# A change to a kernel

A Trainium2 kernel in raw Bass. Each change is traced through the code before it is run; then its result is given, and at the end why.

## The inputs

From the reference program:

~~~python
D_MODEL = 1024
BATCH = 1
SEQ = 512
DEPTH = 1
DEC_BATCH = 8
DEC_SEQ = 1
PAST_LEN = 2048
PAGE_SIZE = 128
HEAD_DIM = 64
MIX_WIDTH = D_MODEL
SGU_GROUPS = (MIX_WIDTH // 2) // HEAD_DIM
ATT_HEADS = (MIX_WIDTH // 2) // HEAD_DIM
SGU_WIDTH = SGU_GROUPS * HEAD_DIM
ATT_WIDTH = ATT_HEADS * HEAD_DIM
PROJ_COLS = 2 * SGU_WIDTH + 3 * ATT_WIDTH
CHUNK = 128
BLOCK = 128
DILATED_PATTERNS = ((128, 1), (512, 4), (2048, 16))
MAX_WINDOW = 2048
ROPE_THETA = 10000.0
N_EXPERT_GROUPS = 4
EXPERTS_PER_GROUP = 8
N_EXPERTS = N_EXPERT_GROUPS * EXPERTS_PER_GROUP
EXPERT_TOP_K = 2
D_EXPERT = 128
EPS = 1e-6
kernel_name = "hybrid_sgu_dilated_attn_hmoe_step"
_drawn_inputs = setup_inputs
def setup_inputs(seed: int = 0) -> dict:
    key = jax.random.key(seed)
    ks = jax.random.split(key, 20)
    f32 = jnp.float32
    nrm = lambda k, shape, scale: jax.random.normal(k, shape, f32) * scale
    buf = min(MAX_WINDOW, PAST_LEN)
    return {
        "x_prompt": nrm(ks[0], (BATCH, SEQ, D_MODEL), 1.0),
        "x_sample": nrm(ks[1], (DEC_BATCH, DEC_SEQ, D_MODEL), 1.0),
        "cache_win_k": nrm(ks[2], (DEPTH, DEC_BATCH, buf, ATT_HEADS, HEAD_DIM), 1.0),
        "cache_win_v": nrm(ks[3], (DEPTH, DEC_BATCH, buf, ATT_HEADS, HEAD_DIM), 1.0),
        "ln1_g": 1.0 + nrm(ks[4], (DEPTH, D_MODEL), 0.02),
        "w_in": nrm(ks[5], (DEPTH, D_MODEL, PROJ_COLS), D_MODEL ** -0.5),
        "sgu_norm_g": 1.0 + nrm(ks[6], (DEPTH, SGU_GROUPS, HEAD_DIM), 0.02),
        "sgu_w": nrm(ks[7], (DEPTH, SGU_GROUPS, CHUNK, CHUNK), CHUNK ** -0.5),
        "sgu_b": 1.0 + nrm(ks[8], (DEPTH, SGU_GROUPS, CHUNK), 0.02),
        "w_out": nrm(ks[9], (DEPTH, MIX_WIDTH, D_MODEL), MIX_WIDTH ** -0.5),
        "ln2_g": 1.0 + nrm(ks[10], (DEPTH, D_MODEL), 0.02),
        "w_router_group": nrm(ks[11], (DEPTH, D_MODEL, N_EXPERT_GROUPS), D_MODEL ** -0.5),
        "b_router_group": nrm(ks[12], (DEPTH, N_EXPERT_GROUPS), 0.01),
        "w_router_expert": nrm(ks[13], (DEPTH, D_MODEL, N_EXPERTS), D_MODEL ** -0.5),
        "b_router_expert": nrm(ks[14], (DEPTH, N_EXPERTS), 0.01),
        "w_gate": nrm(ks[15], (DEPTH, N_EXPERTS, D_MODEL, D_EXPERT), D_MODEL ** -0.5),
        "w_up": nrm(ks[16], (DEPTH, N_EXPERTS, D_MODEL, D_EXPERT), D_MODEL ** -0.5),
        "w_down": nrm(ks[17], (DEPTH, N_EXPERTS, D_EXPERT, D_MODEL), D_EXPERT ** -0.5),
        "lnf_g": 1.0 + nrm(ks[18], (D_MODEL,), 0.02),
    }
def setup_inputs(seed=0):
    import zlib
    import numpy as np
    out = dict(_drawn_inputs(seed))
    spreads = {}
    factors = {'sgu_norm_g': 2.786, 'ln2_g': 2.704, 'b_router_expert': 5.683, 'lnf_g': 2.908}
    for name, (base, spread) in spreads.items():
        noise = np.random.default_rng([zlib.crc32(name.encode()), seed]).standard_normal(out[name].shape)
        drawn = base * np.exp(spread * noise) if base else spread * noise
        out[name] = __import__('jax').numpy.asarray(drawn.astype(out[name].dtype))
    for name, factor in factors.items():
        out[name] = (out[name] * factor).astype(out[name].dtype)
    return out
~~~

## The kernel

This version passes the check below. Parts that the changes do not touch are left out, as marked.

~~~python
from contextlib import ExitStack
import numpy as np
import concourse.bass as bass
from concourse import mybir
F32 = mybir.dt.float32
I32 = mybir.dt.int32
F16 = mybir.dt.float16
ALU = mybir.AluOpType
ACT = mybir.ActivationFunctionType
AX = mybir.AxisListType.X
P = 128
D = 1024
KD = D // P
SEQ = 512
NS = 8
NT = SEQ // P + 1
HEADS, HD = 8, 64
W = HEADS * HD
PAST = 2048
DILATIONS = (1, 4, 16)
NPAT = len(DILATIONS)
NG, EPG = 4, 8
NE = NG * EPG
# ... lines 24 to 30 left out
EPS = 1e-6
SCALE = HD ** -0.5
NEG = -1e30
H_UP, W_UP = 16.0, 64.0
# ... lines 35 to 45 left out
C_GCODE = C_M100 + EPG
# ... lines 47 to 52 left out
def rows_of(t):
    return P if t < NT - 1 else NS
def constants():
# ... lines 56 to 76 left out
    c[:, C_GCODE:C_GCODE + NT * NG] = np.tile(np.arange(NG) - 100, NT)
# ... lines 78 to 97 left out
UNIT = {u: n for n, u in enumerate(UNITS)}
# ... lines 99 to 104 left out
TURNS = [("h", 2 * t + c) for t in range(NT) for c in range(2)]
# ... lines 106 to 108 left out
TURN_BANK = [n % 2 for n in range(TURNS.index(("sgu", 0)))] + [1] * (NT - 1)
TURN_BANK += [n % 2 for n in range(len(TURNS) - len(TURN_BANK))]
TURN = {u: n for n, u in enumerate(TURNS)}
# ... lines 112 to 117 left out
TWOS = [(i, c) for i in range(4) for c in range(HEADS // 2)]
# ... lines 119 to 121 left out
for _b, _rest in enumerate(([("u", 0)], [("u", 1)], [("u", 2)], [("u", 3.0)], [("u", 3.5), ("mix", 0), ("mix", 1)],
                            [("mix", 2), ("mix", 3), ("u", 4.0)], [("u", 4.5)], [])):
    FILL += [("pv", _b, part) for part in range(NPAT)]
    for _kind, _t in _rest:
        FILL += [(_kind, int(_t), part) for part in range(1 if _kind == "mix" else KD)
# ... lines 127 to 129 left out
def finished_in(n):
    return [(kind, t) for kind, t, part in fill_of(n) if kind == "mix" or kind != "pv" and part == KD - 1]
# ... lines 132 to 139 left out
def build(nc, x_prompt, x_sample, cache_k, cache_v, ln1_g, w_in, sgu_g, sgu_wt, sgu_w, sgu_bt, sgu_b,
          w_out, ln2_g, w_router, b_router, w_gate, w_up, w_down, lnf_g, const,
          y_prompt, y_sample, k_prompt, v_prompt, k_sample, v_sample, sgu_v_sample):
    h2_dram = nc.dram_tensor("h2_rows", (ROWS, D), F32, kind="Internal").ap()
    q_dram = nc.dram_tensor("sample_q", (NS, W), F32, kind="Internal").ap()
    y2_dram = nc.dram_tensor("expert_rows", (2 * ROWS, D), F32, kind="Internal").ap()
    with ExitStack() as ctx:
        def sb(name, shape, dt=F32):
            return ctx.enter_context(nc.sbuf_tensor(name, shape, dt))
        def sem(name):
            return ctx.enter_context(nc.semaphore(name))
        x = sb("x", [P, NT, D])
        hflat = sb("tokens_split", [P, KD * (SEQ + NS)])
        wflat = sb("weights_split", [P, 2 * KD * W])
        mid = sb("middle", [P, 4096 + 3072 + KD * P + 512])
        gain = sb("gain", [P, D])
        big = sb("big", [P, 4 * 6144])
        ident = sb("ident", [P, P])
        ones = sb("ones", [P, P], F16)
        half_consts = sb("half_consts", [P, 2, P], F16)
        ltri = sb("ltri", [P, P])
        iota = sb("iota", [P, TOTAL])
# ... lines 162 to 167 stand in the diff
        stat = sb("stat", [P, 72])
        epsc = sb("epsc", [P, 1])
        flag = sb("flag", [P, 1], I32)
        def cut(base, at, *shape):
            n = int(np.prod(shape))
            v = base[:, at:at + n]
            if len(shape) == 2:
                return v.rearrange("p (a b) -> p a b", a=shape[0])
# ... lines 176 to 179 left out
        h2T, gv = cut(mid, 7168, KD, P), mid[:, 8192:8704]
        before_h, iota_h = half_consts[:, 0, :], half_consts[:, 1, :]
        m100 = small[:, 0:EPG]
        gcode = small[:, EPG:EPG + NT * NG].rearrange("p (t g) -> p t g", t=NT)
        o = EPG + NT * NG
# ... lines 185 to 205 left out
        hbuf = cut(big, 15872, 2, D)
# ... lines 207 to 214 left out
        hT = hflat[:, :].bitcast(F16).rearrange("p (a k n) -> p a k n", a=2, k=KD)
        wg = wflat[:, :].bitcast(F16).rearrange("p (s a k n) -> p s a k n", s=2, a=2, k=KD)
# ... lines 217 to 222 left out
        places = [ew[:, slot] for slot in range(4)] + [once, sixth]
        yrow = cut(wflat, 6144, 2, D)
        xg = cut(hflat, 0, 2, D)
        xT = cut(hflat, 2048, 2, KD, P)
        s_sb = cut(att, 0, 2, 512)
        p_sb = cut(att, 1024, 2, 512)
        pt_sb = cut(att, 2048, 2, 512)
        qb = cut(att, 3072, 2, 512)
# ... lines 231 to 236 stand in the diff
        at = [0]
        def route(*shape):
            n = int(np.prod(shape))
            v = cut(att, at[0], *shape)
            at[0] += n
            return v
        onehot_p = route(NT * P).bitcast(F16).rearrange("p (a b) -> p a b", a=2 * NT)
# ... lines 244 to 248 left out
        L = route(NT, NG + NE)
        gmax, gsum, gp = route(NT), route(NT), route(NT)
        ge = route(NT, NG)
        gpick = route(NT, NG)
        gidx = route(NT)
        lmul = route(NT, NE)
# ... lines 255 to 261 left out
        O = route(NT * NE).bitcast(F16).rearrange("p (a e) -> p a e", a=2 * NT)
        OX = route(2 * NT, NE)
# ... lines 264 to 271 left out
        banks = [ctx.enter_context(nc.psum_tensor(f"bank{i}", [P, 512], F32)) for i in range(8)]
        acc, tp, sbk, ptb, ovb = banks[0:2], banks[2:4], banks[4:6], banks[6], banks[7]
        fin = ptb[:, 512 - 4 * NS:512]
        x_in = [sem(f"x_in{t}") for t in range(NT)]
        gain_in = sem("gain_in")
        ident_in, rope_in, mask_in, consts_in, gv_in, wt_in, wt_mask = [
            sem(n) for n in ("ident_in", "rope_in", "mask_in", "consts_in", "gv_in", "wt_in", "wt_masked")]
        w_loaded = [[sem(f"w_piece{i}_in_{place}") for i in range(PIECES)] for place in "ab"]
        kq_in = [sem(f"keys_and_q_in{i}") for i in range(2)]
        q_stored = sem("q_stored")
        v_in = [sem(f"v_in{i}") for i in range(2)]
        squares, h_ready = sem("squares"), sem("h_ready")
        tp_ready, tp_free_a, tp_free_d = sem("tp_ready"), sem("tp_free_scalar"), sem("tp_free_vector")
        turn_high, w_high, w_split, fin_high = sem("turn_high"), sem("w_high"), sem("w_split"), sem("fin_high")
        va_sum, va_root = sem("va_sum"), sem("va_root")
        acc_ready, free_d, free_a = sem("acc_ready"), sem("acc_free_vector"), sem("acc_free_scalar")
        q_ready, k_ready = sem("q_ready"), sem("k_ready")
        s_ready, masked_s, exp_done, p_scaled, p_turned, pt_copied, pv_done, att_high, att_low = [
            sem(n) for n in ("s_ready", "masked_s", "exp_done", "p_scaled", "p_turned", "pt_copied", "pv_done",
                             "att_high", "att_low")]
        ones_set, eps_set, rooted = sem("ones_set"), sem("eps_set"), sem("rooted")
        prods, sums = sem("prods"), sem("sums")
        self_s, st_ready, sall_ready, sexp, sp_ready, stb_ready, ptm_zeroed, ptm_ready, sample_pv, heads_masked, fin_ready, fin_copied, v_high, v_split = [
            sem(n) for n in ("self_s", "st_ready", "sall_ready", "sexp", "sp_ready", "stb_ready", "ptm_zeroed", "ptm_ready",
# ... lines 296 to 301 stand in the diff
        picks, ranks, onehots, tabs, tab_ready, flag_ready, cnt_ready = [
            sem(n) for n in ("picks", "ranks", "onehots", "tabs", "tab_ready", "flag_ready", "cnt_ready")]
        zeroed = sem("zeroed")
        gu_in = [sem(f"gate_up_in{i}") for i in range(SLOTS)]
        down_in = [sem(f"down_in{i}") for i in range(SLOTS)]
        gidx_copied, sidx_copied = sem("gidx_copied"), sem("sidx_copied")
        x_landed = [sem(f"x_landed{i}") for i in range(2)]
        y_landed = [sem(f"y_landed{i}") for i in range(2)]
        turned, xt_a, xt_d, gu_done, silu_done, hid_done, hid_turned, hid_copied, down_done, y_a, y_d = [
            sem(n) for n in ("turned", "x_copied_scalar", "x_copied_vector", "gate_up_done", "silu_done", "hid_done",
                             "hid_turned", "hid_copied", "down_done", "y_copied_scalar", "y_copied_vector")]
        out_k, out_v, out_s, y_out = sem("out_k"), sem("out_v"), sem("out_s"), sem("y_out")
        rows_in = [sem(f"rows_in{t}") for t in range(NT)]
        mixed, sq3, y_ready = sem("mixed"), sem("sq3"), sem("y_ready")
# ... lines 316 to 319 left out
        gate_v = [w[0].rearrange("e (p k) f -> p e (k f)", k=KD) for w in (w_gate, w_up)]
# ... lines 321 to 327 left out
        def left(eng, unit):
            scalar, count = evacuated(UNIT[unit])
            eng.wait_ge(free_a if scalar else free_d, count)
        def wait_turned_out(eng, unit):
            split, count = turned_out(TURN[unit])
            eng.wait_ge(tp_free_d if split else tp_free_a, count)
# ... lines 334 to 339 left out
        def _(sp):
            sp.dma_start(x[:, 0, :], xp[0]).then_inc(x_in[0], 16)
            sp.dma_start(x[:, 1, :], xp[1]).then_inc(x_in[1], 16)
            def load_w(n):
                if n == 4:
                    sp.wait_ge(self_s, 1)
                    sp.wait_ge(tp_ready, TURN[("k", NT - 2)] + 1)
                    sp.wait_ge(out_k, 32)
                elif n >= 1:
                    sp.wait_ge(w_split, PIECES * n)
                if n < 5:
                    at = GROUP_AT[W_ORDER[n]]
                    src = w_in_v[:, :, at:at + W]
                else:
                    src = w_out_v[:, :, (n - 5) * W:(n - 4) * W]
                for i, dst in enumerate(pieces(n)):
                    sp.dma_start(dst, src[:, 2 * i:2 * i + 2, :]).then_inc(w_loaded[n // 4][i], 16)
            def load_k(b):
                if b >= 2:
                    sp.wait_ge(prods, b - 1)
                for p_, dil in enumerate(DILATIONS):
                    src = cache_k[0, b, PAST - P * dil:PAST:dil].rearrange("j h d -> j (h d)")
                    sp.dma_start(kring[:, b % 2, p_, :], src).then_inc(kq_in[b % 2], 16)
            def load_q(b):
                sp.dma_start(qb[:, b % 2, :], q_dram[b].partition_broadcast(P)).then_inc(kq_in[b % 2], 16)
            def load_v(b):
                if b >= 2:
                    sp.wait_ge(v_split, b - 1)
                for p_, dil in enumerate(DILATIONS):
                    src = cache_v[0, b, PAST - P * dil:PAST:dil].rearrange("j h d -> j (h d)")
                    sp.dma_start(vr[:, b % 2, p_, :], src).then_inc(v_in[b % 2], 16)
# ... lines 371 to 374 left out
            sp.dma_start(cos[:, :, :], const[:, C_ROPE:C_ROPE + NT * HD].rearrange("p (t n) -> p t n", t=NT)).then_inc(rope_in, 16)
            sp.dma_start(sin[:, :, :], const[:, C_ROPE + NT * HD:C_LTRI].rearrange("p (t n) -> p t n", t=NT)).then_inc(rope_in, 16)
            load_k(0)
            load_w(1)
            load_k(1)
            sp.dma_start(gvb, sgu_g.partition_broadcast(P)).then_inc(gv_in, 16)
            sp.dma_start(mask, const[:, C_MASK:C_MASK + 4 * P]).then_inc(mask_in, 16)
# ... lines 382 to 388 stand in the diff
            sp.dma_start(b0[:, :], sgu_b.partition_broadcast(NS)).then_inc(consts_in, 16)
            load_w(2)
            sp.wait_ge(q_ready, NT)
            sp.dma_start(q_dram, qs[0:NS]).then_inc(q_stored, 16)
            sp.wait_ge(q_stored, 16)
            load_q(0)
            load_q(1)
# ... lines 396 to 424 left out
            sp.wait_ge(tp_ready, TURN[("sgu", NT - 1)] + 1)
# ... lines 426 to 428 left out
            sp.wait_ge(h2w[0], 16)
            whole(1)
            sp.wait_ge(out_v, 32)
            sp.wait_ge(h2w[1], 16)
# ... lines 433 to 436 left out
            for t in range(NT):
                sp.wait_ge(h2w[t], 16)
            sp.wait_ge(r_done, NT)
# ... lines 440 to 462 left out
            rows = big[:, 0:2 * NT * D].rearrange("p (t k n) -> p t k n", t=NT, k=2)
            for t in LAST_ORDER:
                n = rows_of(t)
                for k in range(2):
                    at = k * ROWS + t * P
                    sp.dma_start(rows[0:n, t, k], y2_dram[at:at + n, :]).then_inc(rows_in[t], 16)
            for i, t in enumerate(LAST_ORDER):
                sp.wait_ge(y_ready, i + 1)
                sp.dma_start(yp[t] if t < NT - 1 else ys, x[0:rows_of(t), t, :]).then_inc(y_out, 16)
            sp.wait_ge(y_out, 16 * NT)
        @block.gpsimd
        def _(pool):
            nc.gpsimd.memset(epsc[:], EPS).then_inc(eps_set, 1)
# ... lines 476 to 478 left out
            for b in range(NS):
# ... lines 480 to 486 left out
                nc.gpsimd.tensor_tensor(
                    prod[:, :, :], kring[:, b % 2],
                    qb[:, b % 2, :].unsqueeze(1).to_broadcast([P, NPAT, W]), ALU.mult).then_inc(prods, 1)
# ... lines 490 to 499 left out
            for t in range(NT):
                pool.wait_ge(h2_ready, t + 1)
                pool.dma_start(h2_dram[t * P:t * P + rows_of(t), :], h2n[0:rows_of(t), t % 2, :]).then_inc(h2w[t], 16)
# ... lines 503 to 505 left out
            for t in range(NT):
                pool.wait_ge(h2w[t], 16)
# ... lines 508 to 551 left out
        def _(act):
            act.dma_start(gain[:, :], ln1_g.partition_broadcast(P)).then_inc(gain_in, 16)
            act.dma_start(ident[:, :], const[:, C_IDENT:C_IDENT + P]).then_inc(ident_in, 16)
            def turn(unit, dst):
                n = TURN[unit]
                m = dst.shape[-1]
                act.wait_ge(tp_ready, n + 1)
                src = tp[TURN_BANK[n]][:, 0:4 * m].rearrange("p (c m) -> p c m", c=4)
                nc.scalar.activation(dst, src, ACT.Copy).then_inc(tp_free_a, 1)
            def turn_split(unit, dst):
                n = TURN[unit]
                m = dst.shape[-1]
                act.wait_ge(tp_ready, n + 1)
                src = tp[TURN_BANK[n]][:, 0:4 * m].rearrange("p (c m) -> p c m", c=4)
                nc.scalar.activation(dst, src, ACT.Copy, scale=H_UP).then_inc(turn_high, 1)
            def split_high(n, i):
# ... lines 568 to 570 left out
                nc.scalar.activation(wg[:, n % 2, 0, 2 * i:2 * i + 2, :], pieces(n)[i], ACT.Copy,
                                     scale=W_UP).then_inc(w_high, 1)
            def cols(t):
                return slice(t * P, t * P + rows_of(t))
            def root(sem_, count, v):
                act.wait_ge(sem_, count)
                nc.scalar.activation(v, v, ACT.Sqrt, bias=epsc[0:v.shape[0], :]).then_inc(rooted, 1)
            act.wait_ge(eps_set, 1)
            def square(t):
                act.wait_ge(x_in[t], 16)
                if t >= 2:
                    act.wait_ge(tp_ready, 2 * (t - 1))
                n = rows_of(t)
                nc.scalar.activation(hbuf[0:n, t % 2, :], x[0:n, t, :], ACT.Square, scale=D ** -0.5,
                                     accum_out=stat[0:n, t:t + 1]).then_inc(squares, 1)
# ... lines 586 to 606 left out
            def copy_unit(unit, dst):
                n = UNIT[unit]
                act.wait_ge(acc_ready, n + 1)
                nc.scalar.activation(dst, acc[n % 2][0:dst.shape[0], 0:W], ACT.Copy, scale=UNDO).then_inc(free_a, 1)
# ... lines 611 to 613 left out
            def va(t):
                n, rows = UNIT[("va", t)], rows_of(t)
# ... lines 616 to 620 left out
                nc.scalar.activation(sqt[0:rows], z, ACT.Square, scale=UNDO * HD ** -0.5).then_inc(free_a, 1)
                act.wait_ge(va_sum, t + 1)
                r8 = stat[0:rows, 48:56]
                nc.scalar.activation(r8, r8, ACT.Sqrt, bias=epsc[0:rows, :]).then_inc(va_root, 1)
# ... lines 625 to 628 left out
            def exps(n):
# ... lines 630 to 633 left out
                nc.scalar.activation(p_sb[:, n % 2, 0:width], s_sb[:, n % 2, 0:width], ACT.Exp, scale=-1.0,
                                     bias=negm[:, n:n + 1], accum_out=den[:, n:n + 1]).then_inc(exp_done, 1)
            def copy_pt(n):
                width = P * (TASKS[n][0] + 1)
                act.wait_ge(p_turned, n + 1)
                if n >= 2:
                    act.wait_ge(pv_done, n // 2)
                nc.scalar.activation(pt_sb[:, n % 2, 0:width], ptb[:, 0:width], ACT.Copy).then_inc(pt_copied, 1)
            def high_v(b):
# ... lines 643 to 645 left out
                if b >= 1:
                    act.wait_ge(sample_pv, b)
                nc.scalar.activation(vsplit[:, 0], vr[:, b % 2], ACT.Copy, scale=V_UP).then_inc(v_high, 1)
            def high_att(t):
                act.wait_ge(pv_done, 4 * (t + 1))
                nc.scalar.activation(attT[:, 0, :, cols(t)], ovb[:, :].rearrange("p (c m) -> p c m", c=4), ACT.Copy,
                                     scale=H_UP).then_inc(att_high, 1)
# ... lines 653 to 657 left out
            for n in range(len(TASKS)):
# ... lines 659 to 663 left out
                for kind, t in finished_in(n):
                    if kind != "mix":
                        copy_unit((kind, t), (vv if kind == "v" else uu)[0:rows_of(t), t, :])
# ... lines 667 to 672 left out
                if n == 5:
                    act.wait_ge(sall_ready, 1)
                    nc.scalar.activation(sall, sall, ACT.Exp, bias=stat[0:64, 11:12],
                                         accum_out=stat[0:64, 12:13]).then_inc(sexp, 1)
            high_att(NT - 2)
            act.wait_ge(fin_ready, 1)
            nc.scalar.activation(hT[:, 0, 4:8, cols(NT - 1)], fin.rearrange("p (c b) -> p c b", c=4),
                                 ACT.Copy, scale=H_UP * UNDO_PV).then_inc(fin_high, 1)
            turn_head("sgu", NT - 1)
            for i in range(PIECES):
# ... lines 683 to 708 stand in the diff
            nc.scalar.activation(ex, ex, ACT.Exp).then_inc(eexp, 1)
            act.wait_ge(h2_ready, NT)
            act.dma_start(gain[:, :], lnf_g.partition_broadcast(P)).then_inc(gain_in, 16)
            def copy_x(n, b):
                act.wait_ge(turned, n + 1)
                nc.scalar.activation(xT[:, b, 0:4, :], sbk[0][:, :].rearrange("p (k c) -> p k c", k=4),
                                     ACT.Copy).then_inc(xt_a, 1)
            def silu(n, b):
                act.wait_ge(gu_done, n + 1)
                nc.scalar.activation(sg[:, b], (ptb, ovb)[b][:, 0:FE], ACT.Silu).then_inc(silu_done, 1)
            def copy_hidden(n, b):
                act.wait_ge(hid_turned, n + 1)
                nc.scalar.activation(hidT[:, b], (ptb, ovb)[b][:, 2 * FE:2 * FE + P], ACT.Copy).then_inc(hid_copied, 1)
            def copy_y(n, b, first=False):
# ... lines 723 to 725 left out
                nc.scalar.activation(yrow[:, b, 0:512], (acc, tp)[b][0][:, :], ACT.Copy).then_inc(y_a, 1)
# ... lines 727 to 742 left out
            for i, t in enumerate(LAST_ORDER):
                n = rows_of(t)
                act.wait_ge(mixed, i + 1)
                nc.scalar.activation(hflat[0:n, 0:D], x[0:n, t, :], ACT.Square, scale=D ** -0.5,
                                     accum_out=stat[0:n, 24 + t:25 + t]).then_inc(sq3, 1)
                root(sq3, i + 1, stat[0:n, 24 + t:25 + t])
        @block.vector
        def _(dve):
            steps = {dv: 0, dv_more: 0}
            def step(ins, chain=dv):
                steps[chain] += 1
                ins.then_inc(chain, 1)
                dve.wait_ge(chain, steps[chain])
            V = nc.vector
            def low(unit, dst):
# ... lines 758 to 760 left out
                src = tp[TURN_BANK[n]][:, 0:4 * m].rearrange("p (c m) -> p c m", c=4)
# ... lines 762 to 773 left out
            dve.wait_ge(gain_in, 16)
            def norm(t):
                n = rows_of(t)
                dve.wait_ge(rooted, t + 1)
                step(V.reciprocal(stat[0:n, 5 + t:6 + t], stat[0:n, t:t + 1]))
                V.scalar_tensor_tensor(out=hbuf[0:n, t % 2, :], in0=x[0:n, t, :], scalar=stat[0:n, 5 + t:6 + t],
                                       in1=gain[0:n, :], op0=ALU.mult, op1=ALU.mult).then_inc(h_ready, 1)
            def rope(kind, t):
# ... lines 782 to 787 left out
                half = HD // 2
# ... lines 789 to 791 left out
                if kind == "q" and 2 <= t < NT - 1:
                    dve.wait_ge(tp_ready, TURN[("q", t - 2)] + 1)
                V.tensor_tensor(d3, z, tb(cos, 0, HD), ALU.mult)
                V.tensor_tensor(t3[:, :, 0:half], z[:, :, half:HD], tb(sin, 0, half), ALU.mult)
                V.tensor_tensor(t3[:, :, half:HD], z[:, :, 0:half], tb(sin, half, HD), ALU.mult).then_inc(free_d, 1)
                dve.wait_ge(free_d, evacuated(u)[1])
                V.tensor_tensor(dst, dst, rtmp[0:n], ALU.add).then_inc(q_ready if kind == "q" else k_ready, 1)
                dve.wait_ge(q_ready if kind == "q" else k_ready, t + 1)
            def sum_prod(b):
                dve.wait_ge(prods, b + 1)
                V.tensor_reduce(sT[:, :, b * HEADS:(b + 1) * HEADS],
                                prod[:, :, :].rearrange("p a (h n) -> p a h n", h=HEADS), AX, ALU.add).then_inc(sums, 1)
# ... lines 804 to 832 left out
            V.tensor_reduce(stat[0:NS, 32:40], pr.rearrange("p (h n) -> p h n", h=HEADS), AX, ALU.add).then_inc(self_s, 1)
            def add_mask(n):
# ... lines 835 to 839 left out
                V.tensor_tensor_reduce(out=s_sb[:, n % 2, 0:width], in0=sbk[n % 2][:, 0:width],
                                       in1=mask[:, (3 - i) * P:4 * P], scale=-SCALE, scalar=3.0e38,
                                       op0=ALU.add, op1=ALU.min, accum_out=negm[:, n:n + 1]).then_inc(masked_s, 1)
# ... lines 843 to 848 left out
            def low_att(t):
                dve.wait_ge(att_high, t + 1)
                V.scalar_tensor_tensor(out=attT[:, 1, :, cols(t)], in0=ovb[:, :].rearrange("p (c m) -> p c m", c=4),
                                       scalar=H_UP, in1=attT[:, 0, :, cols(t)],
                                       op0=ALU.mult, op1=ALU.subtract).then_inc(att_low, 1)
            def va(t):
# ... lines 855 to 859 left out
                V.tensor_reduce(r8, sqt[0:n].rearrange("p (h n) -> p h n", h=HEADS), AX, ALU.add).then_inc(va_sum, 1)
# ... lines 861 to 879 left out
            R = NS * HEADS
            def sample_scores():
# ... lines 882 to 888 left out
                V.tensor_scalar(stat[0:R, 11:12], stat[0:R, 13:14], -1.0, None, ALU.mult).then_inc(sall_ready, 1)
# ... lines 890 to 895 left out
            def sample_columns():
                dve.wait_ge(stb_ready, 1)
                dve.wait_ge(ptm_zeroed, 1)
                src = tp[1][:, 0:NPAT * R].rearrange("p (a r) -> p a r", a=NPAT)
# ... lines 900 to 903 left out
                for b, cols_ in diagonal:
                    V.scalar_tensor_tensor(out=ptm[:, :, b, 1, cols_], in0=src[:, :, cols_], scalar=P_UP,
                                           in1=ptm[:, :, b, 0, cols_], op0=ALU.mult, op1=ALU.subtract)
                V.tensor_scalar(own, tp[1][0:NS, NPAT * R:(NPAT + 1) * R], P_UP * V_UP, None, ALU.mult).then_inc(ptm_ready, 1)
            def mix(j):
                u = UNIT[("mix", j)]
                dve.wait_ge(acc_ready, u + 1)
                for g in range(2):
                    cols_ = slice((2 * j + g) * HD, (2 * j + g + 1) * HD)
                    src = acc[u % 2][:, g * 256:(g + 1) * 256].rearrange("p (t n) -> p t n", t=4)
                    last = V.scalar_tensor_tensor(out=uu[:, 0:4, cols_], in0=src,
                                                  scalar=bcol[:, 2 * j + g:2 * j + g + 1], in1=uu[:, 0:4, cols_],
                                                  op0=ALU.add, op1=ALU.mult)
# ... lines 917 to 922 left out
            for n in range(len(TASKS)):
# ... lines 924 to 927 left out
                for kind, t in finished_in(n):
                    if kind == "mix":
                        if t == 0:
                            left(dve, ("u", NT - 2))
# ... lines 932 to 938 left out
                    V.scalar_tensor_tensor(out=vsplit[:, 1], in0=vr[:, b % 2], scalar=V_UP, in1=vsplit[:, 0],
                                           op0=ALU.mult, op1=ALU.subtract).then_inc(v_split, 1)
                if n in TURN_AFTER:
                    low_head(*TURN_AFTER[n])
                if n in (1, 3):
                    sum_prod(NS - 2 + n // 2)
                if n == 5:
# ... lines 946 to 951 stand in the diff
                if n == 9:
                    sample_columns()
                if n == 10:
                    step(V.tensor_tensor(h8(tmp8), h8(vs_), g8(w00[:, :]), ALU.mult))
                    step(V.tensor_tensor(h8(tmp8), h8(tmp8), g8(b0[:, :]), ALU.add))
            left(dve, ("u", NT - 1))
            V.tensor_tensor(us, us, tmp8, ALU.mult).then_inc(sgu_s_ready, 1)
            dve.wait_ge(sample_pv, NS)
# ... lines 960 to 962 left out
            V.scalar_tensor_tensor(out=hT[:, 1, 4:8, cols(NT - 1)], in0=fin.rearrange("p (c b) -> p c b", c=4),
                                   scalar=H_UP * UNDO_PV, in1=hT[:, 0, 4:8, cols(NT - 1)],
                                   op0=ALU.mult, op1=ALU.subtract).then_inc(fin_copied, 1)
            low_head("sgu", NT - 1)
            for i in range(PIECES):
                split_low(6, i)
            def add_out(t, half):
                n, u = rows_of(t), UNIT[("out", 2 * t + half)]
                dve.wait_ge(acc_ready, u + 1)
# ... lines 972 to 1004 stand in the diff
            step(V.tensor_tensor(gpick, L4, over_t(gmax, NG), ALU.is_ge))
            step(V.tensor_tensor(gpick, gpick, gcode, ALU.mult))
            step(V.tensor_reduce(gidx, gpick, AX, ALU.min))
            step(V.tensor_tensor(gpick, over_r(m100[:, 0:NG]), over_t(gidx, NG), ALU.is_equal))
            og = gpick.unsqueeze(3).to_broadcast([P, NT, NG, EPG])
            le4 = L[:, :, NG:NG + NE].rearrange("p t (g e) -> p t g e", g=NG)
            lm4 = lmul.rearrange("p t (g e) -> p t g e", g=NG)
            step(V.tensor_tensor(lm4, le4, og, ALU.mult))
            step(V.tensor_reduce(sel, lmul.rearrange("p t (g e) -> p t e g", g=NG), AX, ALU.add))
            for k, s_ in enumerate((sel, sel2)):
# ... lines 1015 to 1017 left out
                step(V.tensor_tensor(pickt, pickt, over_r(m100), ALU.mult))
                step(V.tensor_reduce(i12[:, k, :], pickt, AX, ALU.min))
                step(V.tensor_tensor(ok, over_r(m100), over_t(i12[:, k, :], EPG), ALU.is_equal))
                if k == 0:
                    step(V.scalar_tensor_tensor(out=sel2, in0=ok, scalar=NEG, in1=sel, op0=ALU.mult, op1=ALU.add))
            V.tensor_tensor(ex, m12[:, 1, :], m12[:, 0, :], ALU.subtract).then_inc(eexp_in, 1)
            for k in range(2):
                rows_ = slice(k * NT, (k + 1) * NT)
                ins = V.tensor_tensor(
                    O[:, rows_].rearrange("p t (g e) -> p t g e", g=NG), og,
                    o12[:, rows_, :].unsqueeze(2).to_broadcast([P, NT, NG, EPG]), ALU.mult)
# ... lines 1029 to 1031 left out
            V.tensor_reduce(par, by_pair[:, :, :, 1], AX, ALU.add)
            step(V.tensor_tensor(pair_hot, by_pair[:, :, :, 0], by_pair[:, :, :, 1], ALU.add))
            V.tensor_tensor(val_q[0], pair_hot.unsqueeze(2).to_broadcast([P, 2 * NT, 2, PAIRS]),
                            val[:, :, :].unsqueeze(3).to_broadcast([P, 2 * NT, 2, PAIRS]), ALU.mult)
            dve.wait_ge(ranks, 1)
            pre = acc[0][:, 0:NT * NE].rearrange("p (t n) -> p t n", t=NT)
            for k in range(2):
                rows_ = slice(k * NT, (k + 1) * NT)
                ins = V.tensor_tensor(OX[:, rows_], pre, O[:, rows_], ALU.mult)
            step(ins)
            step(V.tensor_reduce(rk, OX, AX, ALU.add))
            V.tensor_scalar(r2, rk, float(CAP), 1000.0, ALU.is_ge, ALU.mult)
            step(V.scalar_tensor_tensor(out=r1, in0=par, scalar=float(CAP), in1=rk, op0=ALU.mult, op1=ALU.add))
# ... lines 1045 to 1050 left out
            def table(part, a, b, bank):
                m = b - a
                dve.wait_ge(tabs, part + 1)
                src = bank[:, 0:2 * m].rearrange("p (v n) -> p v n", v=2)
                dst = tab.rearrange("p (v n) -> p v n", v=2)[:, :, a:b]
                V.tensor_scalar(dst, src, FAR, None, ALU.add).then_inc(tab_ready, 1)
# ... lines 1057 to 1087 left out
            def copy_x(n, b):
                dve.wait_ge(turned, n + 1)
                V.tensor_copy(xT[:, b, 4:8, :], sbk[1][:, :].rearrange("p (k c) -> p k c", k=4)).then_inc(xt_d, 1)
            def hidden(n, b):
                dve.wait_ge(silu_done, n + 1)
                V.tensor_tensor(hid[:, b], (ptb, ovb)[b][:, FE:2 * FE], sg[:, b], ALU.mult).then_inc(hid_done, 1)
# ... lines 1094 to 1115 left out
            rows = big[:, 0:2 * NT * D].rearrange("p (t k n) -> p t k n", t=NT, k=2)
            dve.wait_ge(gain_in, 48)
            def add_rows(t):
# ... lines 1119 to 1123 left out
                V.scalar_tensor_tensor(out=xt, in0=rows[0:n, t, 1], scalar=gates[0:n, 1, t:t + 1], in1=xt,
                                       op0=ALU.mult, op1=ALU.add).then_inc(mixed, 1)
            def final_norm(i, t):
# ... lines 1127 to 1129 left out
                dve.wait_ge(rooted, 2 * NT + i + 1)
# ... lines 1131 to 1139 left out
        def _(pe):
            T = nc.tensor
            def turns(unit, parts):
                n = TURN[unit]
                bank = TURN_BANK[n]
                if bank in TURN_BANK[:n]:
                    before = n - 1 - TURN_BANK[:n][::-1].index(bank)
                    wait_turned_out(pe, TURNS[before])
                m = parts[0].shape[0]
                for c, src in enumerate(parts):
                    ins = T.transpose(tp[bank][:, c * m:(c + 1) * m], src, ident[0:m, 0:m])
                ins.then_inc(tp_ready, 1)
            def quarter(rows, base=0):
                return [rows[:, base + c * P:base + (c + 1) * P] for c in range(4)]
# ... lines 1154 to 1211 left out
            def pv(c):
                i, chunk = TWOS[c]
                pe.wait_ge(pt_copied, 2 * c + 2)
                if chunk == 0:
                    left(pe, ("v", i))
                    if i >= 1:
                        pe.wait_ge(att_low, i)
# ... lines 1219 to 1224 left out
                ins.then_inc(pv_done, 1)
            R = NS * HEADS
            def turn_scores():
                pe.wait_ge(sums, NS)
                pe.wait_ge(self_s, 1)
                pe.wait_ge(consts_in, 128)
                for p_ in range(NPAT):
                    T.transpose(tp[0][0:R, p_ * P:(p_ + 1) * P], sT[:, p_, :], ident[:, :])
                T.matmul(tp[0][0:R, 384:392], bindT, stat[0:NS, 32:40], start=True, stop=True).then_inc(st_ready, 1)
            def turn_probs():
# ... lines 1235 to 1237 left out
                T.matmul(tp[1][0:NS, NPAT * R:(NPAT + 1) * R], bind, diag, start=True, stop=True).then_inc(stb_ready, 1)
            def sample_values(b, p_):
# ... lines 1240 to 1251 left out
                if p_ == NPAT - 1:
                    ins.then_inc(sample_pv, 1)
            def mix(j):
# ... lines 1255 to 1259 left out
                for g in range(2):
                    ins = T.matmul(acc[u % 2][:, g * 256:(g + 1) * 256], wt[:, 2 * j + g, :],
# ... lines 1262 to 1274 left out
            def turn_head(kind, t):
                left(pe, ("mix", 3))
                turns((kind, t), quarter(uu[:, t]))
# ... lines 1278 to 1281 left out
            for n in range(len(TASKS)):
# ... lines 1283 to 1285 left out
                for piece in fill_of(n):
                    fill(*piece)
                if n % 2 == 1:
                    pv(n // 2)
                if n in TURN_AFTER:
                    turn_head(*TURN_AFTER[n])
                if n == 5:
# ... lines 1293 to 1309 stand in the diff
                free_wait(pe, u)
                pe.wait_ge(w_split, PIECES * (6 + half))
                wait_turned_out(pe, ("sgu", t))
                if t == NT - 1:
                    pe.wait_ge(fin_copied, 1)
                else:
                    pe.wait_ge(att_low, t + 1)
                for k in range(KD):
                    ins = three_passes(acc[u % 2][0:n, :], slice(t * P, t * P + n), k, (5 + half) % 2, slice(0, 512),
                                       attT if k >= 4 and t < NT - 1 else None)
                ins.then_inc(acc_ready, 1)
            project_out(0, 0)
            pe.wait_ge(heads_masked, 1)
            for c in range(4):
                ins = T.matmul(fin[:, c * NS:(c + 1) * NS], masked[:, c * P:(c + 1) * P], bind2, start=True, stop=True)
            ins.then_inc(fin_ready, 1)
            pe.wait_ge(sgu_s_ready, 1)
            turns(("sgu", NT - 1), quarter(uu[0:NS, 4]))
# ... lines 1328 to 1342 stand in the diff
            for k in range(2):
                T.matmul(acc[0][:, 0:NT * NE], before_h, picked[k], start=k == 0, stop=False)
            for t in range(NT - 1):
                later = NT - 1 - t
                for k in range(2):
                    ins = T.matmul(acc[0][:, (t + 1) * NE:NT * NE], ones[:, :],
                                   picked[k][:, t:t + 1, :].to_broadcast([P, later, NE]), start=False,
                                   stop=t == NT - 2 and k == 1)
            ins.then_inc(ranks, 1)
            def table_sums(part, a, b):
                m = b - a
                pe.wait_ge(onehots, part + 1)
                for kt in range(2 * NT):
                    n = rows_of(kt % NT)
                    ins = T.matmul(tp[part][:, 0:2 * m], onehot_p[0:n, kt, :], val_q[part][0:n, kt, :, :],
                                   start=kt == 0, stop=kt == 2 * NT - 1)
                ins.then_inc(tabs, 1)
            wait_turned_out(pe, ("h2", 2 * NT - 1))
            table_sums(0, 0, PAIRS)
            for a in range(2 * NT):
                ins = T.matmul(acc[1][:, 256:256 + NE], ones[:, :], O[:, a, :], start=a == 0, stop=a == 2 * NT - 1)
            ins.then_inc(cnt_ready, 1)
            def turn_x(n, b):
                pe.wait_ge(x_landed[b], gathered(n, b))
                for k in range(KD):
                    ins = T.transpose(sbk[k // 4][:, (k % 4) * P:(k % 4 + 1) * P], xg[:, b, k * P:(k + 1) * P], ident[:, :])
                ins.then_inc(turned, 1)
            def gate_up(base, j):
# ... lines 1371 to 1374 left out
                for k in range(KD):
                    for e in range(2):
                        ins = T.matmul((ptb, ovb)[b][e * CAP:(e + 1) * CAP, 0:2 * FE], xT[:, b, k, e * CAP:(e + 1) * CAP],
                                       places[slot][:, 0:2, e, k * FE:(k + 1) * FE], start=k == 0, stop=k == KD - 1)
                ins.then_inc(gu_done, 1)
            def turn_hidden(n, b):
                pe.wait_ge(hid_done, n + 1)
                T.transpose((ptb, ovb)[b][:, 2 * FE:2 * FE + P], hid[:, b], ident[:, :]).then_inc(hid_turned, 1)
# ... lines 1383 to 1456 left out
~~~

## The check

Each version is built for the chip and then run in the instruction-level simulator with its race detector on. The run must end, and the outputs must be finite and agree with the reference within bounds. A version can fail by a data race, a semaphore race, a deadlock, NaN or inf, wrong values, a read of memory that it has not written, or a refusal by the build. The simulator fills memory that was never written with NaN and refuses most reads of bytes that still belong to an earlier tile. The race detector takes semaphore waits and drains, with what follows from them, as order. Queue order serves between TensorE's matmuls and transposes, except in the row-tile case below; on another engine it does not order a compute instruction's write after an earlier compute instruction's read, whatever the distance. It also counts as data races, when nothing orders them, two engines on one PSUM bank and 32-partition quadrant, reads included; two matmuls from different row tiles of one tiling mode into one bank and quadrant; and two Pool instructions in which different Q7 cores both read or both write the same 16 partitions, the cores being counted from each operand's start partition. A wait on an engine's compute instruction covers its earlier compute instructions. Most reads of SBUF or PSUM bytes last written under another tensor's name are refused, padding included.

## Change 1, to the kernel above

~~~diff
--- before.py
+++ after.py
@@ -162,6 +162,7 @@
         small = sb("small", [P, C_END - C_M100])
         sT = sb("sT", [P, NPAT, NS * HEADS])
         wr = sb("wr", [P, KD, NG + NE])
+        gcol = sb("gcol", [P, KD])
         rbias = sb("rbias", [P, NG + NE])
         negm = sb("negm", [P, 32])
         den = sb("den", [P, 32])
@@ -231,6 +232,7 @@
         rtmp = cut(att, 0, W)
         vr = cut(vring, 0, 2, NPAT, W)
         h2n = cut(vring, 0, 2, D)
+        x_sampleT = sT.rearrange("p a b -> p (a b)")[:, 0:KD * NS].rearrange("p (k b) -> p k b", k=KD)
         wt = h2T
         gvb = gv[:, 0:W]
         sall = gv[0:NS * HEADS, 0:NPAT * P + 1]
@@ -296,6 +298,8 @@
                              "sample_pv", "heads_masked", "fin_ready", "fin_copied", "v_high", "v_split")]
         va_ready, sgu_s_ready = sem("va_ready"), sem("sgu_s_ready")
         sq2, h2_ready, r_done = sem("sq2"), sem("h2_ready"), sem("router_done")
+        gcol_in, wr_scaled, half_ms, times_gain = [sem(n) for n in ("gcol_in", "wr_scaled", "half_ms", "times_gain")]
+        rms_inverse, logits_done = sem("rms_inverse"), sem("logits_done")
         h2w = [sem(f"h2_written{t}") for t in range(NT)]
         dv, dv_more = sem("vector_step"), sem("vector_step_more_rounds")
         gexp_in, gexp, eexp_in, eexp = sem("gexp_in"), sem("gexp"), sem("eexp_in"), sem("eexp")
@@ -382,7 +386,9 @@
             sp.dma_start(ltri[:, :], const[:, C_LTRI:C_LTRI + P]).then_inc(consts_in, 16)
             sp.dma_start(iota[:, :], const[:, C_IOTA:C_IOTA + TOTAL]).then_inc(consts_in, 16)
             sp.dma_start(small[:, :], const[:, C_M100:C_END]).then_inc(consts_in, 16)
-            sp.dma_start(wr[:, :, :], w_router).then_inc(consts_in, 16)
+            by_chunk = w_router.rearrange("p k n -> (p k) n").rearrange("(c p) n -> p c n", p=P)
+            sp.dma_start(wr[:, :, :], by_chunk).then_inc(consts_in, 16)
+            sp.dma_start(gcol[:, :], ln2_g.rearrange("(c p) -> p c", p=P), allow_slow_non_contiguous=True).then_inc(gcol_in, 16)
             sp.dma_start(rbias[:, :], b_router.partition_broadcast(P)).then_inc(consts_in, 16)
             sp.dma_start(bcol[:, :], sgu_bt).then_inc(consts_in, 16)
             sp.dma_start(w00[:, :], sgu_w.partition_broadcast(NS)).then_inc(consts_in, 16)
@@ -683,26 +689,51 @@
                 split_high(6, i)
             act.wait_ge(h_ready, NT)
             act.dma_start(gain[:, :], ln2_g.partition_broadcast(P)).then_inc(gain_in, 16)
-            def square2(t):
-                n = rows_of(t)
-                left(act, ("out", 2 * t + 1))
-                act.wait_ge(sample_pv, NS)
-                if t >= 2:
-                    act.wait_ge(h2w[t - 2], 16)
-                    act.wait_ge(tp_ready, TURN[("h2", 2 * (t - 2) + 1)] + 1)
-                nc.scalar.activation(h2n[0:n, t % 2, :], x[0:n, t, :], ACT.Square, scale=D ** -0.5,
-                                     accum_out=stat[0:n, 16 + t:17 + t]).then_inc(sq2, 1)
-                root(sq2, t + 1, stat[0:n, 16 + t:17 + t])
-            def turn_h2(t):
+            def square2(t, half):
+                n, cols_ = rows_of(t), slice(half * 512, (half + 1) * 512)
+                left(act, ("out", 2 * t + half))
+                total = stat[0:n, 64 + t:65 + t] if half == 0 else stat[0:n, 16 + t:17 + t]
+                nc.scalar.activation(sbk[half][0:n, :], x[0:n, t, cols_], ACT.Square, scale=D ** -0.5,
+                                     accum_out=total).then_inc(sq2, 1)
+            def root2(t):
+                n, v = rows_of(t), stat[0:rows_of(t), 16 + t:17 + t]
+                act.wait_ge(sq2, 2 * t + 2)
+                act.wait_ge(half_ms, t + 1)
+                nc.scalar.activation(v, v, ACT.Sqrt, bias=stat[0:n, 64 + t:65 + t]).then_inc(rooted, 1)
+            def turn_x2(t, c):
+                if t == NT - 1:
+                    turn(("h2", 2 * t + c), x_sampleT[:, 4 * c:4 * c + 4, :])
+                    return
                 if t >= 1:
                     act.wait_ge(r_done, t)
                 else:
                     act.wait_ge(acc_ready, UNIT[("mix", 3)] + 1)
-                for c in range(2):
-                    turn(("h2", 2 * t + c), h2T[:, 4 * c:4 * c + 4, 0:rows_of(t)])
-            for t in range(NT):
-                square2(t)
-                turn_h2(t)
+                turn(("h2", 2 * t + c), h2T[:, 4 * c:4 * c + 4, :])
+            def scale_h2(t):
+                n = rows_of(t)
+                act.wait_ge(rms_inverse, t + 1)
+                act.wait_ge(times_gain, 2 * t + 2)
+                rows = h2n[0:n, t % 2, :]
+                nc.scalar.activation(rows, rows, ACT.Copy, scale=stat[0:n, 16 + t:17 + t]).then_inc(h2_ready, 1)
+            for t in range(3):
+                square2(t, 0)
+                square2(t, 1)
+                root2(t)
+                turn_x2(t, 0)
+                turn_x2(t, 1)
+                scale_h2(t)
+            square2(3, 0)
+            turn_x2(3, 0)
+            square2(3, 1)
+            root2(3)
+            turn_x2(3, 1)
+            scale_h2(3)
+            square2(NT - 1, 0)
+            turn_x2(NT - 1, 0)
+            square2(NT - 1, 1)
+            turn_x2(NT - 1, 1)
+            root2(NT - 1)
+            scale_h2(NT - 1)
             act.wait_ge(gexp_in, 1)
             nc.scalar.activation(ge, ge, ACT.Exp).then_inc(gexp, 1)
             act.wait_ge(eexp_in, 1)
@@ -946,6 +977,9 @@
                     dve.wait_ge(consts_in, 128)
                     V.tensor_copy(before_h, ltri[:, :])
                     V.tensor_copy(iota_h, iota[:, 0:P])
+                    dve.wait_ge(gcol_in, 16)
+                    V.tensor_tensor(wr[:, :, :], wr[:, :, :], gcol[:, :].unsqueeze(2).to_broadcast([P, KD, NG + NE]),
+                                    ALU.mult).then_inc(wr_scaled, 1)
                     sample_scores()
                 if n == 7:
                     sample_probs()
@@ -972,33 +1006,61 @@
                 xh = x[0:n, t, half * 512:(half + 1) * 512]
                 V.scalar_tensor_tensor(out=xh, in0=acc[u % 2][0:n, :], scalar=UNDO, in1=xh,
                                        op0=ALU.mult, op1=ALU.add).then_inc(free_d, 1)
+            def times(t, half):
+                n = rows_of(t)
+                if half == 0 and t >= 2:
+                    dve.wait_ge(h2w[t - 2], 16)
+                left(dve, ("out", 2 * t + half))
+                q = slice(64 * half, 64 * half + 64)
+                V.tensor_tensor(h2n[0:n, t % 2, :].rearrange("p (k q) -> p k q", k=KD)[:, :, q],
+                                x[0:n, t, :].rearrange("p (q k) -> p k q", k=KD)[:, :, q],
+                                gain[0:n, :].rearrange("p (q k) -> p k q", k=KD)[:, :, q], ALU.mult).then_inc(times_gain, 1)
+            def inverse(t):
+                v = stat[0:rows_of(t), 16 + t:17 + t]
+                dve.wait_ge(rooted, NT + t + 1)
+                V.reciprocal(v, v).then_inc(rms_inverse, 1)
+            def logits(t):
+                n = rows_of(t)
+                dve.wait_ge(r_done, t + 1)
+                dve.wait_ge(rms_inverse, t + 1)
+                V.scalar_tensor_tensor(out=L[0:n, t, :], in0=(ptb, ovb)[t % 2][0:n, 0:36],
+                                       scalar=stat[0:n, 16 + t:17 + t], in1=rbias[0:n, :],
+                                       op0=ALU.mult, op1=ALU.add).then_inc(logits_done, 1)
+            def first_half(t):
+                v = stat[0:rows_of(t), 64 + t:65 + t]
+                dve.wait_ge(sq2, 2 * t + 1)
+                V.tensor_scalar(v, v, EPS, None, ALU.add).then_inc(half_ms, 1)
+            dve.wait_ge(pv_done, len(TWOS))
+            step(V.memset(L[:, NT - 1, :], 0.0))
             add_out(0, 0)
             add_out(1, 0)
-            for t in range(NT):
-                n = rows_of(t)
-                if t >= 2:
-                    add_out(t, 0)
+            dve.wait_ge(gain_in, 32)
+            times(0, 0)
+            times(1, 0)
+            add_out(0, 1)
+            times(0, 1)
+            add_out(1, 1)
+            times(1, 1)
+            first_half(0)
+            inverse(0)
+            for t in range(2, NT):
+                add_out(t, 0)
+                times(t, 0)
+                first_half(t - 1)
+                inverse(t - 1)
+                logits(t - 2)
+                if t == NT - 1:
+                    first_half(t)
                 add_out(t, 1)
-                left(dve, ("out", 2 * t + 1))
-                if t == 0:
-                    dve.wait_ge(gain_in, 32)
-                dve.wait_ge(rooted, NT + t + 1)
-                step(V.reciprocal(stat[0:n, 16 + t:17 + t], stat[0:n, 16 + t:17 + t]))
-                V.scalar_tensor_tensor(
-                    out=h2n[0:n, t % 2, :].rearrange("p (k q) -> p k q", k=KD),
-                    in0=x[0:n, t, :].rearrange("p (q k) -> p k q", k=KD), scalar=stat[0:n, 16 + t:17 + t],
-                    in1=gain[0:n, :].rearrange("p (q k) -> p k q", k=KD),
-                    op0=ALU.mult, op1=ALU.mult).then_inc(h2_ready, 1)
+                times(t, 1)
+            inverse(NT - 1)
+            logits(NT - 2)
+            logits(NT - 1)
+            dve.wait_ge(logits_done, NT)
             def over_t(v, m):
                 return v.unsqueeze(2).to_broadcast([P, v.shape[1], m])
             def over_r(v, t=NT):
                 return v.unsqueeze(1).to_broadcast([P, t, v.shape[1]])
-            dve.wait_ge(pv_done, len(TWOS))
-            step(V.memset(L[:, NT - 1, :], 0.0))
-            dve.wait_ge(r_done, NT)
-            lg = ptb[:, 0:NT * (NG + NE)].rearrange("p (t n) -> p t n", t=NT)
-            V.tensor_tensor(L[:, 0:NT - 1, :], lg[:, 0:NT - 1, :], over_r(rbias[:, :], NT - 1), ALU.add)
-            step(V.tensor_tensor(L[0:NS, NT - 1, :], lg[0:NS, NT - 1, :], rbias[0:NS, :], ALU.add))
             L4 = L[:, :, 0:NG]
             step(V.tensor_reduce(gmax, L4, AX, ALU.max))
             V.tensor_tensor(ge, L4, over_t(gmax, NG), ALU.subtract).then_inc(gexp_in, 1)
@@ -1293,17 +1355,24 @@
                     turn_scores()
                 if n == 8:
                     turn_probs()
-            def router(t):
+            def router(t, half):
                 n = rows_of(t)
-                wait_turned_out(pe, ("h2", 2 * t + 1))
-                for k in range(KD):
-                    ins = T.matmul(ptb[0:n, t * 36:(t + 1) * 36], h2T[:, k, 0:n], wr[:, k, :],
+                src = h2T if t < NT - 1 else x_sampleT
+                wait_turned_out(pe, ("h2", 2 * t + half))
+                if t == 0:
+                    pe.wait_ge(fin_copied, 1)
+                elif t == 1:
+                    pe.wait_ge(att_low, NT - 1)
+                else:
+                    pe.wait_ge(logits_done, t - 1)
+                for k in range(4 * half, 4 * half + 4):
+                    ins = T.matmul((ptb, ovb)[t % 2][0:n, 0:36], src[:, k, 0:n], wr[:, k, :],
                                    start=k == 0, stop=k == KD - 1)
-                ins.then_inc(r_done, 1)
-            def h2_turns(t):
-                pe.wait_ge(h2_ready, t + 1)
-                for c in range(2):
-                    turns(("h2", 2 * t + c), quarter(h2n[0:rows_of(t), t % 2, :], c * 512))
+                if half == 1:
+                    ins.then_inc(r_done, 1)
+            def x_turns(t, half):
+                left(pe, ("out", 2 * t + half))
+                turns(("h2", 2 * t + half), quarter(x[0:rows_of(t), t, :], half * 512))
             def project_out(t, half):
                 n = rows_of(t)
                 u = UNIT[("out", 2 * t + half)]
@@ -1328,15 +1397,33 @@
             project_out(1, 0)
             project_out(0, 1)
             project_out(1, 1)
-            h2_turns(0)
-            for t in range(2, NT):
-                project_out(t, 0)
-                router(t - 2)
-                project_out(t, 1)
-                h2_turns(t - 1)
-            router(NT - 2)
-            h2_turns(NT - 1)
-            router(NT - 1)
+            pe.wait_ge(wr_scaled, 1)
+            x_turns(0, 0)
+            x_turns(0, 1)
+            project_out(2, 0)
+            router(0, 0)
+            router(0, 1)
+            x_turns(1, 0)
+            x_turns(1, 1)
+            project_out(2, 1)
+            router(1, 0)
+            router(1, 1)
+            project_out(3, 0)
+            x_turns(2, 0)
+            x_turns(2, 1)
+            project_out(3, 1)
+            router(2, 0)
+            router(2, 1)
+            x_turns(3, 0)
+            project_out(4, 0)
+            x_turns(3, 1)
+            project_out(4, 1)
+            router(3, 0)
+            router(3, 1)
+            x_turns(4, 0)
+            router(4, 0)
+            x_turns(4, 1)
+            router(4, 1)
             pe.wait_ge(picks, 1)
             left(pe, ("out", 2 * NT - 1))
             picked = [O[:, k * NT:(k + 1) * NT, :] for k in range(2)]
~~~

### Trace

1. The diff, hunk by hunk.
- It adds `gcol` [P, 8], 32 bytes a partition.
- `x_sampleT` is an [P, 8, 8] view of the first 64 columns of `sT` (192 columns).
- Six semaphores are new: `gcol_in`, `wr_scaled`, `half_ms`, `times_gain`, `rms_inverse`, `logits_done`.
- SP loads `wr` by chunk, and loads `gcol` from `ln2_g`.
- ACT: `square2` works by half into `sbk[half]`, with `stat` columns 64+t and 16+t. `root2`, `turn_x2` and `scale_h2` are new.
- DVE at n == 5 multiplies `wr` by `gcol`.
- DVE: `times`, `inverse`, `logits` and `first_half` are new, and the memset of `L` moves earlier.
- PE: `router` works by half into `ptb`/`ovb`, `x_turns` turns `x`, and the schedule is new.

2. Router algebra. The old h2n had column k*128+q = x column 8q+k, so `w_router[p, k]` holds weight row 8p+k. `"p k n -> (p k) n"` restores row 8p+k, and `"(c p) n -> p c n"` gives row 128c+p. `quarter(x[...], half * 512)` makes slot k hold x column 128k+p, which matches. `gcol` is `"(c p) -> p c"`, the gain of the same row. `logits` multiplies by the inverse rms and adds `rbias`. The result is inv·(x·gain·w)+b, as before.

3. Is `wr` whole when scaled and when read? The eight `consts_in` loads still give 128, and DVE waits for 128 and `gcol_in` 16. PE takes `pe.wait_ge(wr_scaled, 1)` before any router. The operation is in place, element by element. The gcol transfer has 1024 runs of 4 bytes, far below 65,535 per engine. It is slow, but it carries `allow_slow_non_contiguous=True`; the printed lines do not show the builder's view of that keyword.

4. Space. The printed large tensors: x 20480, hflat 16640, wflat 32768, mid 34816, gain 4096, big 98304, together 207104 bytes. Adding ident, ones, half_consts, ltri, sT, wr, rbias, negm, den, stat, epsc and flag gives 211512. The limit is about 212992, and `iota` and `small` remain, whose sizes stand in left-out lines, so the total cannot be formed. The growth is 32 bytes. A small risk stays open.

5. Mean square. `square2(t, 0)` sums columns 0..511 into stat 64+t, and the second half goes into 16+t. `first_half` adds EPS to the former, and Sqrt takes it as bias: sqrt(ms0+ms1+EPS), which is right. The ACT order of squares is (0,0),(0,1),...,(4,0),(4,1), so `sq2` 2t+1 names the first half of t. `rooted` is 5 before root2(0) and 6 after, and `inverse(0)` waits NT+1 = 6. Columns 64..68 lie within 72. Earlier users of them, if any, are in left-out lines.

6. `sbk` as scratch. The last DVE read of it is `add_mask`, and `exps` consumes `masked_s` before ACT leaves the tasks. No other engine uses those banks until `turn_x`, which follows the routing tables. Two ACT writes to `sbk[0]`, t=0 and t=1, are separated by `act.wait_ge(sq2, 2)` in root2. For (3,0) and (4,0), root2(3) waits 8. The writes are fp32, one bank of 512 columns, and legal.

7. Can `scale_h2(0)` start early? The DVE order of `times` is (0,0),(1,0),(0,1),(1,1). `times_gain >= 2` is therefore met after times(1,0), with times(0,1) still to write slot 0. That would be a fault alone. However, ACT first waits `rms_inverse` 1, and `inverse(0)` is issued after times(1,1) on DVE. A wait on an engine's compute instruction covers its earlier compute instructions, so both halves are in. For t=1, inverse(1) follows times(2,0). From t=2 the count 2t+2 is exact.

8. `times` columns. In x, q 0..63 with k 0..7 are columns 0..511, the half just added; `left(dve, ("out", 2*t+half))` orders it. add_out(0,1) writes 512..1023, disjoint from what times(0,0) reads. For t=2, slot 0 is rewritten after `h2w[0]` 16, hence after the ACT scaling and the store. The first use of the vring bytes follows `dve.wait_ge(sample_pv, NS)`. `gain` is reloaded by ACT only after h2_ready NT, which needs all ten times.

9. `turn_x2` and h2T. For t=1 ACT waits r_done 1, after router(0) has read h2T; t=3 waits 3. For t=4 it writes `x_sampleT`. The reader of `sT` is turn_scores on PE, covered by the tp_ready wait on a much later PE instruction; the DVE writes into sT came before that through `sums`. `m = 8` matches the [P,4,8] destination.

10. Router banks. router(0) writes ptb, where `fin` was read, after `fin_copied`. router(1) writes ovb after att_low 4, the last DVE read, which follows att_high. router(2) goes to ptb with logits_done 1, router(3) to ovb with 2, router(4) to ptb with 3. Between router(4,0) and router(4,1) only a tp bank is written, so the accumulation bits hold. `start` falls at k=0 only.

11. Deadlock, first trips. DVE reaches first_half(0) after add_out(1,1). ACT has issued square2(0,0) on the free of out 0. root2(0) needs half_ms 1, then inverse(0). PE turns x(0), and ACT copies and scales. In loop t=2, add_out(2,0) needs project_out(2,0), which follows x_turns(0,1). times(2,0) needs h2w[0], which has no later dependence. logits(0) needs router(0), issued after project_out(2,0). Then x_turns(1) and project_out(2,1) feed add_out(2,1).

12. Trips t=3 and t=4. router(1) needs turn_x2(1,*), which needs root2(1) and first_half(1), both before add_out(2,1). For t=4, add_out(4,0) needs router(2) (logits_done 1) and x_turns(3,0). inverse(3) needs root2(3), behind turn_x2(3,0), whose turn came before project_out(4,0). first_half(4) needs square2(4,0), behind turn_x2(3,1) and scale_h2(3). x_turns(3,1) is before project_out(4,1) and needs out 7, and inverse(3) was already issued. It moves. The tail: router(4,0) needs logits(2), issued earlier; x_turns(4,1) needs out 9; root2(4) follows turn_x2(4,1); inverse(4), logits(3) and logits(4) complete. No cycle appears.

13. Early `L` memset. L lies in `att`, over score, probability or q buffers. `pv_done` 16 covers pt_sb and, through its chain, s_sb and p_sb; qb was consumed before sums NS. The masked heads were read before `fin_ready`, which DVE followed by way of the fin copy. attT's place is left out, but 2048 words could not lie in the 4096 already used by four live buffers. The final reads wait `logits_done` NT.

14. Other waits on moved events. SP's `h2w[0]` now implies add_out(1,1), and `h2w[1]` implies add_out(2,0), each at least as late as before. The unit orders of add_out and of the turns are unchanged, so the free counts agree. Later DVE writes to x follow ACT's gexp, which follows times_gain 10.

15. Operands. `logits` has one PSUM input. The Copy with a [P,1] scale is a pointer operand that the Trainium skill's ScalarE page allows.

16. Weighing. No fault follows from the printed lines. The riskiest new access is the in-place scaling of h2n with its too-small count of 2, closed by `act.wait_ge(rms_inverse, t + 1)` with inverse(0) behind times(1,1). What remains open is the space total, left-out aliases and the DMA keyword. The forecast is a pass.

Verdict before the run: it passes the check (chance of passing: 84 in 100).

### Result

The version passed the check. It also gave the right result on a Trainium2 chip.

## Why change 1 passed

A near version failed with a data race:

~~~text
PsumBankConflict: PSUM bank conflict (core 0): PE WRITE(bank6) and the earlier DVE READ(bank6) both use PSUM bank 6, partitions 0-31, and nothing orders them: the earlier instruction is DVE instruction #321 and engine PE is only synchronized with DVE instructions through #319.
[cut]
~~~

From that version to this one:

~~~diff
--- before.py
+++ after.py
@@ -300,5 +300,5 @@
         sq2, h2_ready, r_done = sem("sq2"), sem("h2_ready"), sem("router_done")
         gcol_in, wr_scaled, half_ms, times_gain = [sem(n) for n in ("gcol_in", "wr_scaled", "half_ms", "times_gain")]
-        rms_inverse = sem("rms_inverse")
+        rms_inverse, logits_done = sem("rms_inverse"), sem("logits_done")
         h2w = [sem(f"h2_written{t}") for t in range(NT)]
         dv, dv_more = sem("vector_step"), sem("vector_step_more_rounds")
@@ -1024,7 +1024,7 @@
                 dve.wait_ge(r_done, t + 1)
                 dve.wait_ge(rms_inverse, t + 1)
-                return V.scalar_tensor_tensor(out=L[0:n, t, :], in0=ptb[0:n, t * 36:(t + 1) * 36],
-                                              scalar=stat[0:n, 16 + t:17 + t], in1=rbias[0:n, :],
-                                              op0=ALU.mult, op1=ALU.add)
+                V.scalar_tensor_tensor(out=L[0:n, t, :], in0=(ptb, ovb)[t % 2][0:n, 0:36],
+                                       scalar=stat[0:n, 16 + t:17 + t], in1=rbias[0:n, :],
+                                       op0=ALU.mult, op1=ALU.add).then_inc(logits_done, 1)
             def first_half(t):
                 v = stat[0:rows_of(t), 64 + t:65 + t]
@@ -1056,5 +1056,6 @@
             inverse(NT - 1)
             logits(NT - 2)
-            step(logits(NT - 1))
+            logits(NT - 1)
+            dve.wait_ge(logits_done, NT)
             def over_t(v, m):
                 return v.unsqueeze(2).to_broadcast([P, v.shape[1], m])
@@ -1359,6 +1360,12 @@
                 src = h2T if t < NT - 1 else x_sampleT
                 wait_turned_out(pe, ("h2", 2 * t + half))
+                if t == 0:
+                    pe.wait_ge(fin_copied, 1)
+                elif t == 1:
+                    pe.wait_ge(att_low, NT - 1)
+                else:
+                    pe.wait_ge(logits_done, t - 1)
                 for k in range(4 * half, 4 * half + 4):
-                    ins = T.matmul(ptb[0:n, t * 36:(t + 1) * 36], src[:, k, 0:n], wr[:, k, :],
+                    ins = T.matmul((ptb, ovb)[t % 2][0:n, 0:36], src[:, k, 0:n], wr[:, k, :],
                                    start=k == 0, stop=k == KD - 1)
                 if half == 1:
~~~

The easiest place to break was PE writing router sums into a bank while DVE still reads the previous logits. The logits reads of tiles 0 to 2 now come in the loop, and those of tiles 3 and 4 after it, so reads fall among later routers. The near version kept every tile in `ptb`, with only different columns. Bank 6 is `ptb`, and its message says PE was synchronized through DVE #319 while the read was #321.

The pair is likely `logits(0)` against `router(1)`. DVE issues `first_half(1)`, `inverse(1)`, `logits(0)`. PE's turn wait follows ACT's `root2(1)`, which waited for `half_ms` 2, so it covers `first_half(1)` but neither of the next two. That gap fits 319 to 321.

The passing version puts odd tiles in `ovb` through `(ptb, ovb)[t % 2]`. `router(1)` therefore shares no bank with `logits(0)`, and `pe.wait_ge(logits_done, t - 1)` holds `router(2)` until `logits(0)` is done. `att_low` 4 and `fin_copied` guard the first use of each bank.

The deciding rule, two engines on one bank and 32-partition quadrant, reads included and at any columns, is in the message and in the Trainium skill's PSUM page. `h2n` is safe too: `inverse(0)` follows `times(1, 1)`. The near version on a chip: not run.

The trace in hindsight. Step 10 decided it: it matched every router to its bank and to its `logits_done` value, though step 16 ranked the `h2n` scaling as riskier; step 7 closes that one correctly. Step 13 is false in "already used by four live buffers": `qb` is dead once `sum_prod` has run at n == 3, before `high_att(0)` can pass `pv_done` 4, so three are live. The 1024 words left still cannot hold 2048, so its conclusion stands. Steps 3, 4, 5 and 13 rested partly on unseen lines: the builder's view of the DMA keyword, the space total, other users of `stat` 64 to 68, and the place of `attT`. The result settles the keyword and the space, and shows no harm from the other two.

To carry over. When reads of a PSUM bank move in among later matmuls, check each matmul against the last read of the whole bank and quadrant, not of its columns, and count which instruction the writer's waits actually reach.
